# A change to a kernel

A Trainium2 kernel in raw Bass. Each change is traced through the code before it is run; then its result is given, and at the end why.

## The inputs

From the reference program:

~~~python
D_MODEL = 1024
BATCH = 1
SEQ = 512
DEPTH = 2
GRID_W = 64
CTX_LEN = 256
N_MIXERS = 2
RET_HEADS = 4
RET_QK_DIM = D_MODEL // RET_HEADS
RET_V_DIM = 2 * D_MODEL // RET_HEADS
RET_CHUNK = 128
ROPE_BASE = 10000.0
NA_HEADS = 16
NA_HEAD_DIM = D_MODEL // NA_HEADS
NA_MAX_KH = 8
NA_KW = 16
FFN_DIM = 2816
CONV_W = 3
NORM_EPS = 1e-6
kernel_name = "hybrid_retention_natten_convffn_dit"
_drawn_inputs = setup_inputs
def setup_inputs(seed: int = 0) -> dict:
    key = jax.random.key(seed)
    ks = jax.random.split(key, 24)
    f32 = jnp.float32
    n_ret = (DEPTH + 1) // 2
    n_na = DEPTH // 2
    kh = min(NA_MAX_KH, SEQ // GRID_W)
    nrm = lambda k, shape, fan_in: jax.random.normal(k, shape, f32) * fan_in ** -0.5
    hk = RET_HEADS * RET_QK_DIM
    hv = RET_HEADS * RET_V_DIM
    dlog0 = jnp.asarray(np.log(-np.log(1.0 - 2.0 ** (-5.0 - np.arange(RET_HEADS)))).astype(np.float32))
    return {
        "x": jax.random.normal(ks[0], (BATCH, SEQ, D_MODEL), f32),
        "c": jax.random.normal(ks[1], (BATCH, D_MODEL), f32),
        "ctx": jax.random.normal(ks[2], (BATCH, CTX_LEN, D_MODEL), f32),
        "c_ctx": jax.random.normal(ks[3], (D_MODEL,), f32),
        "ada_w": nrm(ks[4], (DEPTH, D_MODEL, 6 * D_MODEL), D_MODEL),
        "ada_b": 0.02 * jax.random.normal(ks[5], (DEPTH, 6 * D_MODEL), f32),
        "norm1_w": 1.0 + 0.02 * jax.random.normal(ks[6], (DEPTH, D_MODEL), f32),
        "norm2_w": 1.0 + 0.02 * jax.random.normal(ks[7], (DEPTH, D_MODEL), f32),
        "ret_w_in": nrm(ks[8], (n_ret, D_MODEL, 2 * hk + 2 * hv), D_MODEL),
        "ret_decay_fwd": dlog0[None] + 0.01 * jax.random.normal(ks[9], (n_ret, RET_HEADS), f32),
        "ret_decay_bwd": dlog0[None] + 0.01 * jax.random.normal(ks[10], (n_ret, RET_HEADS), f32),
        "ret_w_out": nrm(ks[11], (n_ret, hv, D_MODEL), hv),
        "na_w_qkv": nrm(ks[12], (n_na, D_MODEL, 3 * D_MODEL), D_MODEL),
        "na_rpb": 0.02 * jax.random.normal(ks[13], (n_na, NA_HEADS, 2 * kh - 1, 2 * NA_KW - 1), f32),
        "na_w_out": nrm(ks[14], (n_na, D_MODEL, D_MODEL), D_MODEL),
        "ffn_w_up": nrm(ks[15], (DEPTH, D_MODEL, 2 * FFN_DIM), D_MODEL),
        "ffn_conv_w": nrm(ks[16], (DEPTH, CONV_W, 2 * FFN_DIM), CONV_W),
        "ffn_conv_b": 0.02 * jax.random.normal(ks[17], (DEPTH, 2 * FFN_DIM), f32),
        "ffn_w_down": nrm(ks[18], (DEPTH, FFN_DIM, D_MODEL), FFN_DIM),
        "final_norm_w": 1.0 + 0.02 * jax.random.normal(ks[19], (D_MODEL,), f32),
    }
def setup_inputs(seed=0):
    import zlib
    import numpy as np
    out = dict(_drawn_inputs(seed))
    spreads = {}
    factors = {'norm1_w': 2.852,
     'norm2_w': 3.109,
     'na_rpb': 49.229,
     'ffn_conv_b': 3.662,
     'final_norm_w': 7.915}
    for name, (base, spread) in spreads.items():
        noise = np.random.default_rng([zlib.crc32(name.encode()), seed]).standard_normal(out[name].shape)
        drawn = base * np.exp(spread * noise) if base else spread * noise
        out[name] = __import__('jax').numpy.asarray(drawn.astype(out[name].dtype))
    for name, factor in factors.items():
        out[name] = (out[name] * factor).astype(out[name].dtype)
    return out
~~~

## The kernel

This version passes the check below. Parts that the changes do not touch are left out, as marked.

~~~python
from contextlib import ExitStack, contextmanager
import numpy as np
import concourse.bass as bass
from concourse import mybir
F32 = mybir.dt.float32
F32R = mybir.dt.float32r
ALU = mybir.AluOpType
ACT = mybir.ActivationFunctionType
P = 128
D = 1024
KC = D // P
LAT, CTX = 512, 256
TOK = LAT + CTX
# ... lines 14 to 16 left out
VC = RV // P
# ... lines 18 to 34 left out
SMALL = (("cond", 16), ("norm_w", 40), ("ada_b", 96), ("dlog", 8), ("cos_r", 8), ("sin_r", 8),
         ("cos_c", 64), ("sin_c", 64), ("conv", 2 * FC * 8), ("ident", P))
# ... lines 37 to 56 left out
    for (t, base, n), (_, k) in zip(was, steps):
# ... lines 58 to 66 left out
        before = self.taken[i].now()
# ... lines 68 to 78 left out
def backbone(nc, x_in, weights, ada_first, ada, cond_rows, small_in, bias_in, masks_in, park, out):
    ctx = ExitStack()
    with ctx:
        def sem(name):
            return ctx.enter_context(nc.semaphore(name))
        def sb(name, shape, dt=F32, stack=ctx):
            return stack.enter_context(nc.sbuf_tensor(name, shape, dt))
# ... lines 86 to 89 left out
        h_hi = sb("h_hi", [P, KC, TOK], F32R)
        h_lo = sb("h_lo", [P, KC, TOK], F32R)
        raw = [sb(f"raw{i}", [P, D]) for i in range(2)]
        w_hi = [sb(f"w_hi{i}", [P, D], F32R) for i in range(2)]
# ... lines 94 to 101 left out
        S = [sb(f"scratch{i}", [P, 1024 if i == 3 else 896]) for i in range(4)]
# ... lines 103 to 113 left out
        ident = cols["ident"]
# ... lines 115 to 152 left out
        o_ps = ctx.enter_context(nc.psum_tensor("o_ps", [P, VC, LAT], F32))
        sums = o_ps[:, 3, 0:2 * TT]
        spread = o_ps[:, 0:2, :].rearrange("p a t -> p (a t)")
        shifts = [o_ps[:, n % 2, 2 * n:2 * n + 2] for n in range(len(PE_SHIFTS))]
# ... lines 157 to 171 left out
        norm_t, h_hi_done, h_lo_done = sem("norm_t"), sem("h_hi_done"), sem("h_lo_done")
# ... lines 173 to 191 left out
        def value_groups(first):
            a0 = [(4 + j, acc[0][:, j * LAT:(j + 1) * LAT]) for j in range(2)]
            if not first:
                return a0, [], [(t, o_ps[:, t, :]) for t in range(4)]
            return a0, [(j, acc[1][:, j * LAT:(j + 1) * LAT]) for j in range(2)], [(t, o_ps[:, t, :]) for t in (2, 3)]
# ... lines 197 to 249 left out
            load_rel(0, 1)
            pool.wait_ge(masks_loaded, 16)
            pool.wait_ge(set_up, 2 + len(zeros))
            pool.wait_ge(rel_in, rels.up(32))
            make_bias(0)
            make_bias(1)
            with turns(pool, NP - 1, [(rels, 32), (biases, 6), (taken, 8)]) as c:
                pool.wait_ge(bias_done, biases.now())
                load_rel(c + 1, 0)
                load_rel(c + 1, 1)
                pool.wait_ge(rel_in, rels.up(32))
                for hh in range(2):
                    pool.wait_ge(s_taken, taken.up(4) + 1)
                    make_bias(hh)
            pool.wait_ge(npv_done, 2 * NP)
            pool.wait_ge(parked, 16)
            pool.dma_start(x[:, 0:4, 0:LAT], park[:, 0:4, :]).then_inc(x_back[0], 16)
            pool.dma_start(x[:, 4:KC, 0:LAT], park[:, 4:KC, :]).then_inc(x_back[1], 16)
        @block.tensor
        def _(pe):
            A = AccLine()
            chunk, diags = Tally(), Tally()
            squares_added, h_split, p_split, gates_split, act_split = (Tally() for _ in range(5))
            v_split, qk_split = Tally(), Tally()
            slot = [0]
            out_at, out_w, out_tiles = [0], [None], {}
            def open_acc():
                i, _, before, _ = A.next()
                if before is not None:
                    pe.wait_ge(acc_taken[i], before)
                return acc[i]
            def open_at(i):
                _, _, before, _ = A.next_at(i)
                if before is not None:
                    pe.wait_ge(acc_taken[i], before)
                return acc[i]
            def next_chunk():
                pe.wait_ge(lo_split, chunk.up())
                i = slot[0]
                slot[0] = 1 - i
                return w_hi[i], w_lo[i]
            def product(tile, w, blocks, hi, lo, parts, ready=None):
                last = len(blocks) - 1
                for n, b in enumerate(blocks):
                    if ready is not None:
                        ready(n)
                    for m, (wt, mv) in enumerate(((w[0], hi), (w[0], lo), (w[1], hi))):
                        for c0, cn, _ in parts:
                            mm = nc.tensor.matmul(tile[:, c0:c0 + cn], wt[:, b * P:(b + 1) * P], mv[:, n, c0:c0 + cn],
                                                  start=(n == 0 and m == 0), stop=(n == last and m == 2))
                mm.then_inc(acc_full, 1)
            def project(hi, lo, parts, ready=None):
                w = next_chunk()
                product(open_acc(), w, range(KC), hi, lo, parts, ready)
            def start():
                pe.wait_ge(set_up, 1)
                token_sums(KC, TOK)
                spread_roots(PARTS)
                pe.wait_ge(cond_done, 1)
                shift_row(1)
                shift_row(2)
            def shift_row(k):
                n = PE_SHIFTS.index(k)
                pe.wait_ge(ada_start_in[k], 16)
                if n == 0:
                    pe.wait_ge(spread_copied, 1)
                elif n > 1:
                    pe.wait_ge(shift_taken, n - 1)
                for j in range(KC):
                    mm = nc.tensor.matmul(shifts[n], ada_start[k][:, 1, j * P:(j + 1) * P], silu_c[:, j, :],
                                          start=(j == 0), stop=(j == KC - 1))
                mm.then_inc(shift_made, 1)
            def token_sums(n, width):
                pe.wait_ge(sq_added, squares_added.up(n))
                for t in range(width // P):
                    mm = nc.tensor.matmul(sums[:, 2 * t:2 * t + 2], ss[:, t * P:(t + 1) * P], ones[:, 0:2], start=True, stop=True)
                mm.then_inc(sums_done, 1)
            def spread_roots(parts):
                pe.wait_ge(roots_ready, diags.up())
                for t in range((parts[-1][0] + parts[-1][1]) // P):
# ... lines 330 to 341 stand in the diff
                                          start=False, stop=(t == width // P - 1))
                mm.then_inc(sums_done, 1)
            def project_two(parts, ready, tiles=None):
                jobs = []
                for j in range(2):
                    w = next_chunk()
                    jobs.append((open_acc() if tiles is None else open_at(tiles[j]), w))
                for n in range(KC):
                    ready(n)
                    for tile, w in jobs:
                        for m, (wt, mv) in enumerate(((w[0], h_hi), (w[0], h_lo), (w[1], h_hi))):
                            for c0, cn, _ in parts:
                                mm = nc.tensor.matmul(tile[:, c0:c0 + cn], wt[:, n * P:(n + 1) * P], mv[:, n, c0:c0 + cn],
                                                      start=(n == 0 and m == 0), stop=(n == KC - 1 and m == 2))
                        if n == KC - 1:
                            mm.then_inc(acc_full, 1)
            def h_ready(first):
                return lambda n: pe.wait_ge(h_lo_done, first + n + 1)
            def head_front(first):
                if first:
                    ready = h_ready(h_split.now())
                    h_split.up(KC)
                    token_values(True, ready)
                for _ in range(4):
                    project(h_hi, h_lo, PARTS)
                if not first:
                    out_projection()
                    token_values(False, None)
            def token_values(first, ready):
                groups = value_groups(first)
                open_at(0)
                if first:
                    open_at(1)
                for s in range(4):
                    wh, wl = next_chunk()
                    for d in range(2):
                        k, last = 2 * s + d, s == 3 and d == 1
                        if ready is not None:
                            ready(k)
                        for group, full in zip(groups, (acc_full, acc_full, v_full)):
                            for t, tile in group:
                                for m, (hs, ws) in enumerate(((h_hi, wh), (h_lo, wh), (h_hi, wl))):
                                    mm = nc.tensor.matmul(tile, hs[:, k, t * P:(t + 1) * P], ws[:, d * RV:(d + 1) * RV],
                                                          start=(k == 0 and m == 0), stop=(last and m == 2))
                            if last and group:
                                mm.then_inc(full, 1)
                        if first and k == 4:
                            shift_row(PE_SHIFTS[4])
                    if s < 3:
                        mm.then_inc(v_used, 1)
                    if first and s < 2:
                        shift_row(PE_SHIFTS[2 + s])
            def scores(i):
                _, _, before, _ = A.next_at(1)
                if i == 0:
                    pe.wait_ge(acc_taken[1], before)
                    pe.wait_ge(qk_lo_done, qk_split.up(4))
                elif i > 1:
                    pe.wait_ge(acc_taken[1], before - 1)
                for k0, q0, qn, c0, _, _, _ in BLOCKS[i]:
                    tile = score_place(i, c0, qn)
                    for d in range(2):
                        for m, (kt, q_left) in enumerate(((qk_hi, qk_hi), (qk_hi, qk_lo), (qk_lo, qk_hi))):
                            mm = nc.tensor.matmul(tile, kt[:, d, k0:k0 + P], q_left[:, 2 + d, q0:q0 + qn],
                                                  start=(d == 0 and m == 0), stop=(d == 1 and m == 2))
                mm.then_inc(acc_full, 1)
            def values(i):
                context = i == 6
                pe.wait_ge(p_lo_done, p_split.up())
                for vc in range(VC):
                    tile = acc[0][:, vc * CTX:(vc + 1) * CTX] if context else o_ps[:, vc, :]
                    for n, (_, _, qn, p0, _, _, t) in enumerate(BLOCKS[i]):
                        c0 = t * RV + vc * P
                        for m, (vt, pt) in enumerate(((vg_hi, p_hi), (vg_hi, p_lo), (vg_lo, p_hi))):
                            mm = nc.tensor.matmul(tile, vt[:, c0:c0 + P], pt[i % 2][:, p0:p0 + qn],
                                                  start=((context or i == 0) and n == 0 and m == 0),
                                                  stop=(i >= 5 and n == len(BLOCKS[i]) - 1 and m == 2))
                mm.then_inc(acc_full if context else pv_done, 1)
            def project_at(i, ready=None):
                w = next_chunk()
                product(open_at(i), w, range(KC), h_hi, h_lo, PARTS, ready)
# ... lines 423 to 465 left out
            def ffn(parts):
                ready = h_ready(h_split.now())
                first = True
                for size in GROUPS:
# ... lines 470 to 475 left out
                    with turns(pe, size - first, A.steps(2) + [(chunk, 2)]):
                        project(h_hi, h_lo, parts)
                        project(h_hi, h_lo, parts)
# ... lines 479 to 507 left out
            def block_scores(i):
                hh, a = divmod(i, QB)
                pe.wait_ge(s_taken, s_left.now() + max(i, 1))
                tile = o_ps[:, 1 + i % 2, :]
# ... lines 512 to 517 left out
            def turn_probs(i):
# ... lines 519 to 521 left out
                for t in range(TILES[a][1] + 2):
                    mm = nc.tensor.transpose(tile[:, t * P:(t + 1) * P], prob[a][:, t * P:(t + 1) * P], ident)
                mm.then_inc(acc_full, 1)
            def pair_values(hh):
# ... lines 526 to 528 left out
                for n, t in enumerate((4, 5, 0, 1, 2, 3)):
                    a0, a1 = (0, QB) if t >= 4 else (max(0, t - 1), min(QB, t + 2))
                    for m, (vt, pt) in enumerate(((nv_hi, pt_hi), (nv_hi, pt_lo), (nv_lo, pt_hi))):
                        mm = nc.tensor.matmul(o_ps[:, 0, a0 * P:a1 * P], vt[:, t, hh, :], pt[:, t, a0 * P:a1 * P],
# ... lines 533 to 547 left out
            def values_or_keys():
                w = next_chunk()
                return open_at(1), w, PARTS, acc_full, h_hi, h_lo
            def queries():
                if q_left.began():
                    pe.wait_ge(q_taken, q_left.now())
                q_left.up()
                return o_ps[:, 3, :], next_chunk(), LATENT, q_full, h_hi, h_lo
            def out_tile(m):
                if m == 2:
                    A.next_at(1)
                    return o_ps[:, 3, :]
                if m in (1, 4):
                    A.next_at(m // 4 ^ 1)
                    return acc[m // 4 ^ 1][:, LAT:]
                return open_at(1 if m in (0, 5, 7) else 0)[:, 0:LAT]
            def outputs(count):
                for b in range(out_at[0], out_at[0] + count):
                    m, n = OUT_ORDER[b]
                    if b % KC == 0:
                        out_w[0] = next_chunk()
                    if n == 0:
                        out_tiles[m] = out_tile(m)
                    w, c = out_w[0], b % KC * P
                    for p, (wt, mv) in enumerate(((w[0], no_hi), (w[0], no_lo), (w[1], no_hi))):
                        mm = nc.tensor.matmul(out_tiles[m], wt[:, c:c + P], mv[:, n, :], start=(n == 0 and p == 0),
                                              stop=(n == NP - 1 and p == 2))
                    if n == NP - 1:
                        mm.then_inc(acc_full, 1)
                    elif b % KC == KC - 1:
                        mm.then_inc(out_used, 1)
                out_at[0] += count
            def turn_pair_values():
                tile = open_at(0)
                for t in range(TT):
                    mm = nc.tensor.transpose(tile[:, t * P:(t + 1) * P], S[2][:, t * P:(t + 1) * P], ident)
                mm.then_inc(acc_full, 1)
            def pair(following):
                pe.wait_ge(acc_taken[1], A.taken[1].now())
                pe.wait_ge(q_taken, q_left.now())
                block_scores(0)
                block_scores(1)
                if following:
                    v = values_or_keys()
                    part(v, 0, 4)
                else:
                    outputs(4)
                for i in range(8):
                    if i + 2 < 8:
                        block_scores(i + 2)
                    if i == 4:
                        pair_values(0)
                    turn_probs(i)
                    if following:
                        if i < 2:
                            part(v, 4 + 2 * i, 6 + 2 * i)
                        elif i == 2:
                            k = values_or_keys()
                            part(k, 0, 2)
                        elif i < 6:
                            part(k, 2 * (i - 2), 2 * (i - 1))
                        elif i == 6:
                            q = queries()
                            part(q, 0, 3)
                        else:
                            part(q, 3, 8)
                    else:
                        if i == 1:
                            pe.wait_ge(no_taken, NP)
                        outputs(3 if i == 6 else 2)
                pair_values(1)
                s_left.up(8)
                pairs_done.up()
                if following:
                    turn_pair_values()
                else:
                    outputs(NP - 1)
                    pe.wait_ge(no_taken, NP + 1)
                    outputs(4 + 4 * NP)
            start()
            head_front(True)
            head_attention(True)
            steps = [(chunk, 16), (diags, 1), (squares_added, VC), (p_split, 7), (v_split, 4), (qk_split, 4), (gates_split, VC)]
            with turns(pe, RH - 1, A.steps_at(*HEAD_A) + steps):
                head_front(False)
# ... lines 633 to 642 stand in the diff
            turn_pair_values()
            pair(True)
            steps = [(chunk, 6), (s_left, 16), (probs_ready, 16), (pairs_done, 2), (q_left, 2)]
            with turns(pe, (NP - 2) // 2, A.steps_at(18, 4) + steps):
                for _ in range(2):
                    pair(True)
# ... lines 649 to 657 stand in the diff
            A = AccLine()
            raws, slot = [Tally(), Tally()], [0]
            roots = Tally()
            squares_added, normed, dists, ropes, p_split, value_steps, o_left = (Tally() for _ in range(7))
            gated_chunks, gates_split, convs, products, decays = Tally(), Tally(), Tally(), Tally(), Tally()
            v_chunks, v_ends = Tally(), Tally()
            def split():
                i = slot[0]
                slot[0] = 1 - i
                act.wait_ge(raw_in[i], raws[i].up(16))
                nc.scalar.activation(w_hi[i][:, :], raw[i][:, :], ACT.Copy).then_inc(hi_split, 1)
            def wait_full():
                i, full, _, after = A.next()
                act.wait_ge(acc_full, full)
                return i, acc[i]
            def wait_after():
                i, full, _, after = A.next()
                act.wait_ge(acc_full, full)
                return i, after
            def squares(src, n, width, loaded=None):
                for k in range(n):
                    if loaded is not None and k % 2 == 0:
                        act.wait_ge(loaded[k // 2], 16)
                    if k >= 2:
                        act.wait_ge(sq_added, squares_added.now() + k - 1)
                    nc.scalar.activation(S[k % 2][:, 0:width], src[:, k, 0:width], ACT.Square).then_inc(sq_done, 1)
                squares_added.up(n)
            def root(n, width):
                nc.scalar.activation(nothing[:, :], ones[:, 0:1], ACT.Sqrt)
                act.wait_ge(sums_done, roots.up())
                t = width // P
                nc.scalar.activation(rms[:, 0:t], sums[:, 0:2 * t].rearrange("p (t c) -> p t c", c=2)[:, :, 0],
                                     ACT.Sqrt, bias=EPS, scale=1.0 / n).then_inc(root_done, 1)
            def x_final():
                act.wait_ge(acc_taken[0], A.taken[0].now())
                act.wait_ge(acc_taken[1], A.taken[1].now())
            def final_square(i, after, m0, j, width, place=None):
                act.wait_ge(acc_taken[i], after)
                act.wait_ge(sq_added, squares_added.up() - 2)
                xm = x[:, bass.ds(m0 + j, 1), 0:width].rearrange("p a t -> p (a t)")
                nc.scalar.activation(S[j % 2 if place is None else place][:, 0:width], xm, ACT.Square)\
                  .then_inc(sq_done, 1)
            def start_norm():
                act.wait_ge(spread_done, 1)
                nc.scalar.activation(ss[:, :], spread[:, 0:TOK], ACT.Copy).then_inc(spread_copied, 1)
                nc.scalar.activation(logs[:, :, 0:2], cols["dlog"].rearrange("p (h c) -> p h c", c=2), ACT.Exp)\
                  .then_inc(logs_done, 1)
                split()
                for k in range(KC):
                    act.wait_ge(norm_t, normed.up())
                    if k >= 2:
                        act.wait_ge(h_lo_done, k - 1)
                    for c0, cn, c in PARTS:
                        ins = nc.scalar.activation(S[k % 2][:, c0:c0 + cn], S[2 + k % 2][:, c0:c0 + cn], ACT.Identity,
                                                   scale=norm_a[:, k, c:c + 1], bias=mod[:, 0, k, c:c + 1])
                    ins.then_inc(h_made, 1)
                    act.wait_ge(h_made, k + 1)
                    nc.scalar.activation(h_hi[:, k, :], S[k % 2][:, 0:TOK], ACT.Copy).then_inc(h_hi_done, 1)
                    if k == 1:
                        split()
                    elif k in (3, 5, 7):
                        value_split()
            def norm(layer, shift, parts):
                width = TOK if len(parts) > 1 else LAT
                root(D, width)
                for k in range(KC):
                    act.wait_ge(norm_t, normed.up())
                    for c0, cn, c in parts:
                        ins = nc.scalar.activation(h_hi[:, k, c0:c0 + cn], S[2 + k % 2][:, c0:c0 + cn], ACT.Identity,
                                                   bias=mod[:, layer, shift + k, c:c + 1])
                    ins.then_inc(h_hi_done, 1)
            def key_hi(j):
                i, tile = wait_full()
                nc.scalar.activation(qk_hi[:, j, LAT:TOK], tile[:, LAT:TOK], ACT.Copy).then_inc(qk_hi_done, 1)
                split()
                act.wait_ge(rope_done, ropes.up())
                nc.scalar.activation(qk_hi[:, j, 0:LAT], S[2][:, 0:LAT], ACT.Copy).then_inc(qk_hi_done, 1)
            def wait_at(i):
                _, full, _, _ = A.next_at(i)
                act.wait_ge(acc_full, full)
# ... lines 738 to 778 left out
            def head_attention(first):
# ... lines 780 to 796 left out
                nc.scalar.activation(vo[:, :, 0:LAT], o_ps[:, :, :], ACT.Copy).then_inc(o_taken, 1)
# ... lines 798 to 915 left out
            def take_queries():
                act.wait_ge(q_full, q_tiles.up())
                for hh in range(2):
                    nc.scalar.activation(nq[0:ND, hh, :], o_ps[hh * ND:(hh + 1) * ND, 3, :], ACT.Copy, scale=ND ** -0.5)\
# ... lines 920 to 927 left out
            def pair(c, following):
# ... lines 929 to 946 left out
                nc.scalar.activation(no_hi[:, bass.ds(c, 1), :].rearrange("p a t -> p (a t)"), o_ps[:, 0, :], ACT.Copy)\
# ... lines 948 to 978 left out
        def _(dve):
# ... lines 980 to 988 left out
            def split():
# ... lines 990 to 992 left out
                nc.vector.tensor_tensor(w_lo[i][:, :], raw[i][:, :], w_hi[i][:, :].bitcast(F32), ALU.subtract)\
# ... lines 994 to 1020 left out
            def start_norm():
# ... lines 1022 to 1047 left out
                def low(k):
                    dve.wait_ge(h_hi_done, h_hi_made.up())
                    nc.vector.tensor_tensor(h_lo[:, k, :], S[k % 2][:, 0:TOK], h_hi[:, k, :].bitcast(F32), ALU.subtract)\
# ... lines 1051 to 1092 left out
            def norm(layer, which, shift, parts, by_column):
# ... lines 1094 to 1111 left out
                for k in range(KC):
                    dve.wait_ge(norm_t, normed.up())
                    dve.wait_ge(h_hi_done, h_hi_made.up())
                    for c0, cn, c in parts:
                        ins = nc.vector.scalar_tensor_tensor(h_lo[:, k, c0:c0 + cn], S[2 + k % 2][:, c0:c0 + cn],
                                                             mod[:, layer, shift + k, c:c + 1],
                                                             h_hi[:, k, c0:c0 + cn].bitcast(F32), ALU.add, ALU.subtract)
# ... lines 1119 to 1381 left out
            def maximum(i):
# ... lines 1383 to 1386 left out
                nc.vector.tensor_tensor_reduce(S[i % 2][:, 0:n], o_ps[:, 1 + i % 2, 0:n], bias[hh][:, MASKS[a], 0:n], 1.0, -3e38,
# ... lines 1388 to 1417 left out
            def take_queries():
                dve.wait_ge(q_full, q_tiles.up())
                for hh in range(2):
                    dve.wait_ge(n_hi_done, n_hi_made.up())
                    ins = nc.vector.scalar_tensor_tensor(nq[ND:P, hh, :], o_ps[hh * ND:(hh + 1) * ND, 3, :], ND ** -0.5,
# ... lines 1423 to 1433 left out
            def pair(c, following):
# ... lines 1435 to 1459 left out
                nc.vector.tensor_tensor(lo, o_ps[:, 0, :], hi.bitcast(F32), ALU.subtract).then_inc(no_taken, 1)
# ... lines 1461 to 1480 left out
            def out_tile(m):
                if m == 2:
                    return 1, o_ps[:, 3, :]
# ... lines 1484 to 1592 left out
def kernel(**inputs):
# ... lines 1594 to 1607 left out
    parts = {
# ... lines 1609 to 1613 left out
        "conv": taps, "ident": np.eye(P, dtype=np.float32),
# ... lines 1615 to 1627 left out
~~~

## The check

Each version is built for the chip and then run in the instruction-level simulator with its race detector on. The run must end, and the outputs must be finite and agree with the reference within bounds. A version can fail by a data race, a semaphore race, a deadlock, NaN or inf, wrong values, a read of memory that it has not written, or a refusal by the build. The simulator fills memory that was never written with NaN and refuses most reads of bytes that still belong to an earlier tile.

## Change 1, to the kernel above

~~~diff
--- before.py
+++ after.py
@@ -330,12 +330,16 @@
                     mm = nc.tensor.matmul(spread[:, t * P:(t + 1) * P], rms[:, t:t + 1].to_broadcast([P, P]), ident,
                                           start=True, stop=True)
                 mm.then_inc(spread_done, 1)
+            def keep_busy(n):
+                for _ in range(n):
+                    nc.tensor.matmul(o_ps[:, 2, 0:P], ident, ident, start=True, stop=True)
             def final_sums(width):
                 pe.wait_ge(sq_added, squares_added.up(KC) - 1)
                 for t in range(width // P):
                     mm = nc.tensor.matmul(sums[:, 2 * t:2 * t + 2], ss[:, t * P:(t + 1) * P], ones[:, 0:2],
                                           start=(t == 0), stop=False)
                 mm.then_inc(sq_added, 1)
+                keep_busy(4)
                 pe.wait_ge(sq_done, squares_added.now())
                 for t in range(width // P):
                     mm = nc.tensor.matmul(sums[:, 2 * t:2 * t + 2], S[1][:, t * P:(t + 1) * P], ones[:, 0:2],
@@ -633,10 +637,14 @@
                 head_attention(False)
             out_projection(True)
             final_sums(TOK)
+            keep_busy(3)
             spread_roots(PARTS)
+            keep_busy(12)
             ffn(PARTS)
             final_sums(TOK)
+            keep_busy(3)
             spread_roots(PARTS)
+            keep_busy(12)
             project_two(PARTS, h_ready(h_split.now()), (1, 0))
             part(queries(), 0, KC)
             pe.wait_ge(set_up, 10)
@@ -649,9 +657,12 @@
             pair(False)
             h_split.up(KC)
             final_sums(LAT)
+            keep_busy(3)
             spread_roots(LATENT)
+            keep_busy(8)
             ffn(LATENT)
             final_sums(LAT)
+            keep_busy(3)
             spread_roots(LATENT)
         @block.scalar
         def _(act):
~~~

### Trace

1. The hunks in order.
 - Hunk 1a adds `keep_busy(n)`: n fp32 matmuls into `o_ps[:, 2, 0:P]` with `ident` as both operands, `start=True, stop=True`, no wait and no increment.
 - Hunk 1b puts `keep_busy(4)` in `final_sums`, between the first sums (bank 3 of `o_ps`) and the wait on `sq_done`.
 - Hunk 2 adds `keep_busy(3)` before and `keep_busy(12)` after `spread_roots`, twice.
 - Hunk 3 adds 3, 8 and 3 after `pair(False)` and around `ffn(LATENT)`.

2. Bank geometry. `o_ps` is `[P, VC, LAT]` F32, and LAT is 512, so each index of dim 1 is 2048 bytes, one bank. `sums` is `o_ps[:, 3, 0:2 * TT]`, which is index 3. `spread` is `o_ps[:, 0:2, :]`, indices 0 and 1, and with TOK = 768 it reaches half of index 1. Index 2 is therefore disjoint from both, and `first_mm` clears only its own bank by the Trainium skill's PSUM page. The open accumulation in `sums` (`start=(t == 0), stop=False`) keeps its bits in bank 3. This closes.

3. Operands. `ident` is `cols["ident"]`, width 128, fp32, and `pe` already uses it in `spread_roots` as the moving operand and in transposes. As stationary operand it is 128 by 128; the output of 128 columns is legal. It was loaded before `start()` ran `spread_roots(PARTS)`, after `set_up`. Legal and written.

4. Who else touches index 2? Writers: `values(i)` by `o_ps[:, vc, :]` for vc 0..3; `token_values` groups t = 2, 3; `block_scores` by `1 + i % 2`, odd i; `shifts`, `n % 2`, only 0 and 1. Readers on the printed lines: ACT's `o_ps[:, :, :]` Copy with `o_taken`, and DVE's `maximum(i)` on `o_ps[:, 1 + i % 2, 0:n]`. FFN code is partly left out, but its printed products use `open_acc()`.

5. First place: `out_projection(True)`, then `final_sums(TOK)`. Is the ACT read `nc.scalar.activation(vo[:, :, 0:LAT], o_ps[:, :, :], ACT.Copy).then_inc(o_taken, 1)` over by then? The first new matmul comes after `pe.wait_ge(sq_added, squares_added.up(KC) - 1)`. Those squares come from x after the output projection, whose `acc_full` ACT must see before `final_square`; ACT's `vo` copy comes earlier on ACT. The projection itself consumes data derived from `vo`, gated and split. Its product needs those splits, so the copy has completed by data dependence. The bank is also shared with `sums`, index 3, which the old code writes at the same point, and the whole-tile copy covers both indices alike. This closes for ACT.

6. Second place: after `ffn(PARTS)`, index 2 has had only the busy matmuls since, as far as printed lines show. Then `keep_busy(12)` is followed by `project_two`, `queries()` on index 3, and later `block_scores(1)` writing index 2. Both are PE writes, and the Trainium skill says matmuls complete in program order. The later scores use `start` flags, hidden in left-out lines but required anyway since the bank held older sums. DVE reads scores after its wait on them, which is after these writes. No conflict.

7. Third place: after `pair(False)`, before `final_sums(LAT)`. Last scores are i = 6 on index 1 and i = 7 on index 2. DVE reads index 2 in `maximum(7)`. `turn_probs(7)` transposes probabilities that derive from that maximum, and its waits are left out but must cover data. The last outputs then follow `pe.wait_ge(no_taken, NP + 1)`. Could DVE or ACT read index 2 after that? `out_tile(2)` is `o_ps[:, 3, :]`, index 3, not 2. `final_sums` opens only after 7 of 8 squares are added, so `maximum(7)` is long past. This closes.

8. Within `final_sums`: the matmuls carry no increment, so `sq_added`, `sq_done` and `sums_done` keep their counts. `mm` in the preceding line had its `then_inc(sq_added, 1)` attached before `keep_busy(4)`. The name `mm` is not returned by `keep_busy`, and the next loop reassigns it. Closed.

9. `keep_busy(3)` before `spread_roots`: while ACT reads `sums` in bank 3 in `root`, PE now writes bank 2, a different bank, so no collision. `keep_busy(12)` after it: readers of `spread` use indices 0 and 1, again different banks. In `ffn`, `turns` loops take Tally steps; the additions lie outside every loop and alter no tally.

10. Reads of busy results: nobody reads index 2 before a new `start`. First `head_attention` is over by then, and `values(0)` starts afresh anyway. Values of the identity are finite.

11. Forecast: a pass. The riskiest access is the first `keep_busy(4)` into index 2 after another engine's reads; `pe.wait_ge(sq_added, squares_added.up(KC) - 1)` together with the data chain closes it. The residual risk is a left-out user of `o_ps` index 2 in `ffn`.

Verdict before the run: it passes the check (chance of passing: 87 in 100).

### Result

The version passed the check. It also gave the right result on a Trainium2 chip.

## Why change 1 passed

A near version failed with a data race:

~~~text
RaceCondition: Single-core race (core 0)
WRITE(h_hi) without proper synchronization with prior op READ(h_hi) which is PE instruction #3593, but this WRITE is only synchronized with PE instructions through #3581.
Prior Instruction I-2295 :  PE Matmult out=[dt.float32@o_ps_set+1024:[[2048, 128], [1, 512]]] in=[dt.float32r@h_hi_set:[[6144, 128], [1, 512]], dt.float32r@w_hi0_set:[[1024, 128], [1, 128]]] start_tensor_calc=True stop_tensor_calc=True tile_size=(128, 128) tile_position=(0, 0) 
[cut]
~~~

From that version to this one:

~~~diff
--- before.py
+++ after.py
@@ -333,5 +333,5 @@
             def keep_busy(n):
                 for _ in range(n):
-                    nc.tensor.matmul(o_ps[:, 2, :], w_hi[0][:, 0:P], h_hi[:, 0, 0:LAT], start=True, stop=True)
+                    nc.tensor.matmul(o_ps[:, 2, 0:P], ident, ident, start=True, stop=True)
             def final_sums(width):
                 pe.wait_ge(sq_added, squares_added.up(KC) - 1)
~~~

The riskiest point is what the filler matmuls read, because they carry no `then_inc` and no wait of their own. In this version `nc.tensor.matmul(o_ps[:, 2, 0:P], ident, ident, start=True, stop=True)` reads only `ident`, and no printed line writes that constant after set-up. A later writer therefore has nothing to be ordered against on the input side.

The near version read `w_hi[0][:, 0:P]` and `h_hi[:, 0, 0:LAT]`. Its message names a WRITE of `h_hi` against the READ by PE instruction #3593, with synchronization only through #3581. The named matmul reads `h_hi_set` and `w_hi0_set` and writes 512 columns, which matches that filler line. ACT's `norm` rewrites `h_hi[:, k, c0:c0 + cn]`; that it is the writer is likely, since the message as printed does not name the writing instruction. `w_hi[0]` is rewritten by `split()`; no run names it, and the lines that order that rewrite are not all printed.

The output side holds because `sums` is index 3 and `spread` indices 0 and 1 of `o_ps`, while the filler writes index 2, 2048 bytes per index; that the earlier readers of index 2 are done rests on the chain in steps 5 to 7, partly in left-out lines. The rule, from the message: an engine's write must be synchronized past every earlier read of the same bytes by another engine, including reads by instructions whose results nobody uses.

The trace in hindsight. Step 3 decided it, with steps 4 to 9 for the output bank: the operand is the constant `ident`. It checked legality and prior writing, but never asked who overwrites the operand later, which is the near version's fault. Step 5 says "the first new matmul comes after" the `sq_added` wait, which is right. Step 7's "`final_sums` opens only after 7 of 8 squares are added" recounts correctly as KC − 1 = 7. One sentence of step 5 is wrong as worded: "The bank is also shared with `sums`, index 3". Index 2 and index 3 are separate banks, as steps 2 and 9 say; only the whole-tile `vo` copy covers both, and the conclusion of the step does not need the sentence. Steps 5 to 7 rest partly on left-out lines: `out_projection`, the rest of `ffn`, the waits in `turn_probs` and `maximum`. The result settles the doubt about users of `o_ps` index 2 in `ffn` for this schedule in the simulator; the chip gave the right result separately.

To carry over. When filler matmuls without an increment are added, check who later overwrites their inputs as well as who uses their output bank: a constant operand that nothing rewrites leaves no unsynchronized read.
